# A change to a kernel

A Trainium2 kernel in Tile for eight cores. Each change is traced through the code before it is run; then its result is given, and at the end why.

## The inputs

From the reference program:

~~~python
D_MODEL = 1024
BATCH = 1
SEQ = 256
DEPTH = 2
N_MEM = 256
EPS = 1e-6
NEG = -1e30
NSA_HEAD_DIM = 64
NSA_HEADS = (D_MODEL // 2) // NSA_HEAD_DIM
NSA_KV_GROUPS = 2
NSA_Q_WIDTH = NSA_HEADS * NSA_HEAD_DIM
NSA_KV_WIDTH = NSA_KV_GROUPS * NSA_HEAD_DIM
L_CMP = 32
D_CMP = 16
CMP_HIDDEN = 2 * NSA_HEAD_DIM
L_SLC = 64
N_SLC_SEL = 16
WINDOW = 512
Q_BLOCK = 128
FORCE_BONUS = 1.0e3
SGU_WIDTH = D_MODEL // 4
SGU_GROUPS = 4
SGU_CHUNK = 128
POOL_WIDTH = D_MODEL // 4
POOL_WINDOWS = (2, 4, 8, 16)
N_BRANCH = 3
IN_SPLITS = (NSA_Q_WIDTH, 6 * NSA_KV_WIDTH, 3 * NSA_HEADS, 2 * SGU_WIDTH, POOL_WIDTH, N_BRANCH * D_MODEL)
IN_WIDTH = NSA_Q_WIDTH + 6 * NSA_KV_WIDTH + 3 * NSA_HEADS + 2 * SGU_WIDTH + POOL_WIDTH + N_BRANCH * D_MODEL
XA_HEADS = 4
XA_HEAD_DIM = 128
XA_WIDTH = XA_HEADS * XA_HEAD_DIM
PEER_HEADS = 8
PEER_KEYS = 128
PEER_EXPERTS = PEER_KEYS * PEER_KEYS
PEER_QDIM = 128
PEER_TOPK = 16
PEER_BLOCK = 128
kernel_name = "hybrid_nsa_sgu_pool_peer_block"
~~~

## The kernel

This version passes the check below. Parts that the changes do not touch are left out, as marked.

~~~python
from concourse import bass, mybir
from concourse.kernels.custom_comms.mesh import (
    tile_mesh_allgather_device,
    tile_mesh_alltoall_device,
)
BF = mybir.dt.bfloat16
F16 = mybir.dt.float16
F32 = mybir.dt.float32
U32 = mybir.dt.uint32
A = mybir.ActivationFunctionType
O = mybir.AluOpType
AX = mybir.AxisListType.X
GROUPS = [list(range(8))]
# ... lines 14 to 26 left out
def kernel(tc, ins, outs):
    nc = tc.nc
    V, S, P, T, Y = nc.vector, nc.scalar, nc.gpsimd, nc.tensor, nc.sync
# ... lines 30 to 34 left out
    with tc.sbuf_pool(name="const", bufs=1) as cp, tc.sbuf_pool(name="wts", bufs=1) as wp, \
            tc.sbuf_pool(name="act", bufs=1) as ap, tc.sbuf_pool(name="wk", bufs=2) as kp, \
            tc.psum_pool(name="ps", bufs=1) as pp:
        def ps(shape, dt=F32, tag="a", bufs=None):
            return pp.tile(shape, dt, name="ps_" + tag, tag=tag, bufs=bufs or {"a": 3, "tr": 2, "s": 3}[tag])
# ... lines 40 to 42 left out
        xsrc = ins["x"][0].rearrange("(a p) d -> p a d", p=128)
        Y.dma_start(out=xn[:, 0, :], in_=xsrc[:, 0, :])
        S.dma_start(out=xn[:, 1, :], in_=xsrc[:, 1, :])
        rowsm = cp.tile([16, 128], BF, name="rowsm")
        S.dma_start(out=rowsm[:], in_=ins["mix_norm"].rearrange("l (k p) -> (l k) p", p=128))
        S.preload_act_table_set(LNEXP)
        W = {}
        def load_win(l, after=None):
# ... lines 51 to 53 left out
            if after is not None:
                P.tensor_copy(w[0:1, 0, 0:1], after)
            src = ins["w_in"][l].rearrange("(k p) c -> p k c", p=128)
            def ld(eng, o, n, col):
                eng.dma_start(out=w[:, :, o:o + n], in_=src[:, :, bass.ds(col, n)])
# ... lines 59 to 80 left out
        def load_merge(l):
# ... lines 82 to 84 left out
            src = ins["w_in"][l].rearrange("(k p) c -> p k c", p=128)
# ... lines 86 to 90 left out
        idf = cp.tile([128, 128], F32, name="idf")
        P.memset(idf[:], 1.0)
        P.affine_select(out=idf[:], in_=idf[:], pattern=[[-1, 128]], compare_op=O.is_equal, fill=0.0, base=0, channel_multiplier=1)
        idb = cp.tile([128, 128], BF, name="idb")
        P.memset(idb[:], 1.0)
        P.affine_select(out=idb[:], in_=idb[:], pattern=[[-1, 128]], compare_op=O.is_equal, fill=0.0, base=0, channel_multiplier=1)
        rows = cp.tile([128, 128], BF, name="rows")
        rows2 = cp.tile([64, 128], BF, name="rows2")
        V.memset(rows[:], 0.0)
        S.dma_start(out=rows[68:70, 0:64], in_=ins["nsa_q_norm"][:, :])
        S.dma_start(out=rows[68:70, 64:128], in_=ins["nsa_q_norm"][:, :])
        S.dma_start(out=rows[70:72, :], in_=ins["nsa_k_norm"][:, 1:3, :].rearrange("l a d -> l (a d)"))
        ones = cp.tile([128, 128], F32, name="ones")
        V.memset(ones[:], 1.0)
        eps = cp.tile([128, 1], F32, name="eps")
        V.memset(eps[:], 1e-6)
# ... lines 107 to 116 stand in the diff
        def rstd_from(out, in_, n):
            S.activation(out=out, in_=in_, func=A.Ln, bias=eps[0:out.shape[0], 0:1], scale=1.0 / n)
            return S.activation(out=out, in_=out, func=A.Exp, scale=-0.5)
        H = ap.tile([128, 8, 2, 256], F16, name="H0", tag="H")
        s0 = wp.tile([128, 2048], F32, name="s0", tag="pqB")
        s1_ = wp.tile([128, 2048], F32, name="s1", tag="pqA")
        st = cp.tile([128, 4], F32, name="st")
        junk = s1_[:, 0:1024]
        def warm(n, tag="s"):
            p = ps([128, 4, 128], tag=tag)
            for _ in range(n):
                T.matmul(p[:], lhsT=idb[:], rhs=bc(idb[:], 1, 4), start=True, stop=True)
        def x0_stage():
# ... lines 130 to 133 left out
            for k4 in range(2):
                p = ps([128, 4, 256], BF, tag="tr")
# ... lines 136 to 139 left out
            pt = ps([128, 16], BF, tag="s")
            T.transpose(pt[:], rowsm[:], idb[0:16, 0:16])
            V.tensor_copy(colsm[:], pt[:])
            rstd_from(st[:, 0:2], st[:, 0:2], 1024)
            D = s1_[:, 1024:1280]
            for a in range(2):
                V.tensor_scalar(D[:, a * 128:a * 128 + 128], idf[:], st[:, a:a + 1], None, O.mult)
            warm(4)
            pr = ps([128, 256], tag="s")
            T.matmul(pr[:], lhsT=ones[:], rhs=D, start=True, stop=True)
            R = s1_[:, 1280:1536]
            V.tensor_copy(R, pr[:])
            for k in range(8):
                hk = s0[:, 256 * k:256 * k + 256]
                V.scalar_tensor_tensor(hk, xT[k // 4][:, k % 4, :], colsm[:, k:k + 1], R, O.mult, O.mult)
                S.activation(out=H[:, k, 0, :], in_=hk, func=A.Copy)
                (V if k % 2 else P).tensor_tensor(H[:, k, 1, :], hk, H[:, k, 0, :], O.subtract)
        bones = cp.tile([128, 128], F32, name="bones")
        V.memset(bones[:], 0.0)
        V.memset(bones[0:64, 0:64], 1.0)
        V.memset(bones[64:128, 64:128], 1.0)
        onesb = cp.tile([1, 64], BF, name="onesb")
        V.memset(onesb[:], 1.0)
        mneg = cp.tile([128, 128], BF, name="mneg")
        V.memset(mneg[:], 0.0)
        cneg = cp.tile([128, 2, 15], BF, name="cneg")
        V.memset(cneg[:], 0.0)
        cmask = cp.tile([128, 2, 15], F32, name="cmask")
        V.memset(cmask[:], 1.0)
# ... lines 169 to 179 stand in the diff
        onesB = cp.tile([128, 128], BF, name="onesB")
        P.tensor_copy(onesB[:], ones[:])
        bonesB = cp.tile([128, 128], BF, name="bonesB")
        P.tensor_copy(bonesB[:], bones[:])
        m0_.__exit__(None, None, None)
        idh = cp.tile([128, 128], F16, name="idh")
        iota_i = cp.tile([128, 128], mybir.dt.int32, name="iota_i")
        iob = cp.tile([128, 128], BF, name="iob")
        self_ = cp.tile([128, 32], F32, name="self")
        selh = cp.tile([128, 32], F16, name="selh")
        mblk = cp.tile([128, 4], F32, name="mblk")
        sel16 = cp.tile([128, 16], F16, name="sel16")
        mb16 = cp.tile([128, 4, 16], F16, name="mb16")
# ... lines 193 to 196 left out
        def late_consts():
            V.tensor_copy(idh[:], idf[:])
            P.iota(iota_i[:], pattern=[[1, 128]], base=0, channel_multiplier=0)
            V.tensor_copy(iob[:], iota_i[:])
            V.tensor_copy(self_[:], idf[:, 0:32])
            for h in range(1, 4):
                V.tensor_tensor(self_[:], self_[:], idf[:, 32 * h:32 * h + 32], O.add)
            V.tensor_copy(selh[:], self_[:])
            V.tensor_reduce(out=mblk[:], in_=idf[:].rearrange("p (h t) -> p h t", h=4), axis=AX, op=O.add)
            with nc.allow_low_precision("zeros and ones"):
                V.tensor_reduce(out=sel16[:], in_=idf[:].rearrange("p (r t) -> p t r", t=16), axis=AX, op=O.add)
# ... lines 208 to 214 left out
        cols = cp.tile([128, 128], F32, name="cols")
        cols2 = cp.tile([128, 64], F32, name="cols2")
        qg = cp.tile([128, 4], F32, name="qg")
        G_MIX, G_XA, G_MEM, G_FFN = 0, 16, 32, 48
        def col(i):
            return cols[:, i:i + 1]
        xo = ap.tile([32, 1024], BF, name="xo", tag="PO")
        P.dma_start(out=xo[:], in_=ins["x"][0, bass.ds(rq * 32, 32), :])
        X = ap.tile([128, 8, 32], F32, name="X")
        def late_cols():
            pt = ps([128, 128], BF, tag="tr")
            T.transpose(pt[:], rows[:], idb[:])
            V.tensor_copy(cols[:], pt[:])
            pt = ps([128, 64], BF, tag="tr")
            T.transpose(pt[:], rows2[:], idb[0:64, 0:64])
            V.tensor_copy(cols2[:], pt[:])
            V.tensor_scalar(qg[:, 0:2], cols[:, 68:70], 0.125, None, O.mult)
            V.tensor_scalar(qg[:, 2:4], cols[:, 64:66], 128 ** -0.5, None, O.mult)
        def x_own():
            p = ps([128, 8, 32], BF, tag="tr")
            for k in range(8):
                T.transpose(p[:, k, :], xo[:, k * 128:k * 128 + 128], idb[0:32, 0:32])
            V.tensor_copy(X[:], p[:])
        pre = {}
        def pin(ins_, after):
            tc.add_manual_dep(ins_.ins, after.ins.name,
                              mybir.DependencyInfo(mybir.DependencyClass.NoSync, mybir.DependencyReason.DATA), reason="order")
        def split(hi, lo, src, tmp_src=None):
            V.tensor_copy(hi, src)
            if lo is not None:
                V.tensor_tensor(lo, src, hi, O.subtract)
        def gelu(out, src_ps, shape, tag):
            p, n = shape
            t = kp.tile([128, 320], F32, name="g_t", tag="g_t")[0:p, 0:n]
            S.activation(out=t, in_=src_ps, func=A.Square)
            V.scalar_tensor_tensor(t, t, 1.0 / C_GELU, src_ps, O.add, O.mult)
            V.tensor_scalar(t, t, -25.0 / C_GELU, None, O.max)
            S.activation(out=t, in_=t, func=A.Exp, scale=-S_GELU * C_GELU)
# ... lines 253 to 264 stand in the diff
            else:
                for k in range(8):
                    T.matmul(p[:], lhsT=onesB[:], rhs=sq[:, k, :], start=k == 0, stop=k == 7)
            xg = kp.tile([128, 8, 32], F32, name="n_xg", tag="n_xg", bufs=1)
            V.tensor_tensor(xg[:], x, bc(gain, 2, 32), O.mult)
            r = kp.tile([128, 32], F32, name="n_r", tag="n_r")
            last = rstd_from(r[:], p[:], 1024)
            if lo is None:
                V.tensor_tensor(hi, xg[:], bc(r[:], 1, 8), O.mult)
            else:
                V.tensor_tensor(xg[:], xg[:], bc(r[:], 1, 8), O.mult)
                split(hi, lo, xg[:])
            return last
        def load_a(l):
# ... lines 279 to 284 left out
            for c in range(2):
                w1 = ins["cmp_w1"][l, c]
# ... lines 287 to 290 left out
            Y.dma_start(out=c2[:], in_=ins["cmp_w2"][l].rearrange("c e d -> e c d"))
            W["cmp2"] = c2
            sw = wp.tile([128, 128], BF, name="sguw", tag="sguw")
            Y.dma_start(out=sw[:], in_=ins["sgu_w"][l, bass.ds(r // 2, 1), :, :].rearrange("a t s -> (a t) s"))
            W["sguw"] = sw
            sb = wp.tile([1, 128], BF, name="sgub", tag="sgub")
            Y.dma_start(out=sb[:], in_=ins["sgu_b"][l, bass.ds(r // 2, 1), :])
            W["sgub"] = sb
            gb = wp.tile([128, 2, 64], BF, name="sgugb", tag="sgugb")
            Y.dma_start(out=gb[:, 0, :], in_=ins["sgu_ln_g"][l, bass.ds((r // 2) * 64, 64)].partition_broadcast(128))
            Y.dma_start(out=gb[:, 1, :], in_=ins["sgu_ln_b"][l, bass.ds((r // 2) * 64, 64)].partition_broadcast(128))
            W["sgugb"] = gb
            pw = wp.tile([128, 64], BF, name="poolw", tag="poolw")
            Y.dma_start(out=pw[64:128, :], in_=ins["pool_w"][l, bass.ds(r // 2, 1), :, :].rearrange("a c d -> (a c) d"))
            W["poolw"] = pw
            la = wp.tile([128, 12, 128], BF, name="lift", tag="lift")
            Y.dma_start(out=la[0:64, 0:8, :], in_=ins["lift_a"][l].rearrange("(h p) c -> p h c", p=64)[:, :, bass.ds(r * 128, 128)])
            Y.dma_start(out=la[0:64, 8:12, :], in_=ins["lift_b"][l].rearrange("(h p) c -> p h c", p=64)[:, :, bass.ds(r * 128, 128)])
            Y.dma_start(out=la[64:128, 0:4, :], in_=ins["lift_c"][l].rearrange("(h p) c -> p h c", p=64)[:, :, bass.ds(r * 128, 128)])
            W["lift"] = la
        def load_b(l, after=None):
            big = wp.tile([128, 16384], BF, name="bigB", tag="B32")
            if after is not None:
                P.tensor_copy(big[0:1, 0:1], after)
            o = 0
            for nm, src, kk, n in (("wo", "w_out", 8, 1024), ("xq", "xa_wq", 8, 512), ("xo", "xa_wo", 4, 1024)):
                t = big[:, o:o + kk * n].rearrange("p (k c) -> p k c", k=kk)
                o += kk * n
                W[nm] = t
                v = ins[src][l].rearrange("(k p) c -> p k c", p=128)
                for k in range(0, kk, 4):
                    Y.dma_start(out=t[:, k:k + 4, :], in_=v[:, k:k + 4, :])
        def load_c(l, half):
            t = wp.tile([128, 4, 1024], BF, name="pq", tag="pqA" if half else "pqB")
            Y.dma_start(out=t[:], in_=ins["peer_wq"][l].rearrange("(k p) c -> p k c", p=128)[:, 4 * half:4 * half + 4, :])
            W["pq", half] = t
            if half:
                kn = wp.tile([128, 128], BF, name="pkn", tag="pkn")
                Y.dma_start(out=kn[:, 0:64], in_=ins["peer_keys1"][l])
                Y.dma_start(out=kn[:, 64:128], in_=ins["peer_keys2"][l])
                W["pkn"] = kn
        KVR = {}
        memT = {}
        def mem_load():
            r = pid_of(Y)
            mn = kp.tile([128, 1024], BF, name="mn", tag="un", bufs=2)
            Y.dma_start(out=mn[:], in_=ins["mem"][0, bass.ds((r % 2) * 128, 128), :])
            memT["mn"] = mn
        def mem_prep():
# ... lines 340 to 344 left out
            V.tensor_scalar(mh, mn[:], st[:, 3:4], None, O.mult)
            m = ap.tile([128, 8, 128], F32, name="memT")
            for k in range(0, 8, 2):
                p = ps([128, 256], tag="tr")
                for j in range(2):
                    T.transpose(p[:, j * 128:j * 128 + 128], mh[:, (k + j) * 128:(k + j + 1) * 128], idf[:])
                S.activation(out=m[:, k:k + 2, :], in_=p[:].rearrange("p (a b) -> p a b", a=2), func=A.Copy)
            memT["m"] = m
        def kv_load(l):
# ... lines 354 to 356 left out
            for i, nm in enumerate(("xa_wk", "xa_wv")):
                Y.dma_start(out=wkv[:, i], in_=ins[nm][l].rearrange("(k p) c -> p k c", p=128)[:, :, bass.ds((r // 2) * 128, 128)])
        def kv_mh(l):
            np_ = 2 if l == 0 else 1
            m = memT["m"]
            mh = ap.tile([128, 8, 2, 128], F16, name="mhT", tag="PO")
            g = bc(cols[:, G_MEM + 8 * l:G_MEM + 8 * l + 8], 2, 128)
            if np_ == 2:
                mg_ = kp.tile([128, 1024], F32, name="mscr", tag="un", bufs=2)
                mg = mg_[:].rearrange("p (k t) -> p k t", k=8)
                P.tensor_tensor(mg, m[:], g, O.mult)
                P.tensor_copy(mh[:, :, 0, :], mg)
                P.tensor_tensor(mh[:, :, 1, :], mg, mh[:, :, 0, :], O.subtract)
            else:
                P.tensor_tensor(mh[:, :, 0, :], m[:], g, O.mult)
            memT["mh"] = mh
        def kv_prep(l):
            np_ = 2 if l == 0 else 1
            DT = F32 if l == 0 else F16
            wkv = memT[l]
            mh = memT["mh"]
            pk = ps([128, 128], tag="s")
            pv = ps([128, 128], tag="s")
            n = 8 * np_
            for i in range(n):
                k, j = divmod(i, np_)
                T.matmul(pk[:], lhsT=wkv[:, 0, k, :], rhs=mh[:, k, j, :], start=i == 0, stop=i == n - 1)
# ... lines 384 to 402 stand in the diff
            UT["ut"] = big[:].rearrange("p (a k e) -> p a k e", a=16, k=8)
        UN = {}
        def u_dma(l, b):
            un = kp.tile([128, 2, 1024], BF, name="un", tag="un", bufs=2)
            Y.dma_start(out=un[:], in_=ins["peer_u"][l, b * 256:(b + 1) * 256, :].rearrange("(a p) d -> p a d", p=128))
            UN[b] = un
        def u_block(l, b):
            ut = UT["ut"]
            un = UN[b]
            for j in range(2):
                a = 2 * b + j
                p = ps([128, 8, 128], BF, tag="tr")
                for k in range(8):
                    T.transpose(p[:, k, :], un[:, j, k * 128:(k + 1) * 128], idb[:])
                V.tensor_copy(ut[:, a, 0:4], p[:, 0:4])
                S.activation(out=ut[:, a, 4:8], in_=p[:, 4:8], func=A.Copy)
            if b + 2 < 8:
                u_dma(l, b + 2)
        def load_v(l, after):
            big = wp.tile([128, 16384], BF, name="bigV", tag="B32")
            vt = big[:].rearrange("p (a d) -> p a d", a=16)
            P.tensor_copy(vt[0:1, 0, 0:1], after)
            for a in range(0, 16, 4):
                Y.dma_start(out=vt[:, a:a + 4, :], in_=ins["peer_v"][l, a * 128:(a + 4) * 128, :].rearrange("(a p) d -> p a d", p=128))
# ... lines 427 to 433 stand in the diff
                n = 8 * np_
                for i in range(n):
                    k, j = divmod(i, np_)
                    if hsrc is None:
                        rhs = H[:, k, j, :] if l == 0 else Hr[:, :, k, :]
                    else:
                        rhs = hsrc[:, k, j, :]
                    T.matmul(out, lhsT=lhsT(k), rhs=rhs, start=i == 0, stop=i == n - 1)
            def hmm_nat(out, hsrc, lo, hi, rhs):
                n = 8 * np_
                for i in range(n):
                    k, j = divmod(i, np_)
                    T.matmul(out, lhsT=hsrc[:, k, j, lo:hi], rhs=rhs(k), start=i == 0, stop=i == n - 1)
            def headnorm(pz, gain, name):
                sq = kp.tile([128, 256], SQ, name="h_sq", tag="h_sq", bufs=2)
                S.activation(out=sq[:], in_=pz[:], func=A.Square)
                p2 = ps([128, 256], tag="s")
                T.matmul(p2[:], lhsT=BON[:], rhs=sq[:], start=True, stop=True)
                r = kp.tile([128, 256], F32, name="h_r", tag="h_r", bufs=2)
                rstd_from(r[:], p2[:], 64)
                o = ap.tile([128, 256], DT, name=name, tag=name)
                V.scalar_tensor_tensor(o[:], pz[:], gain, r[:], O.mult, O.mult)
# ... lines 456 to 458 left out
            pq = ps([128, 256], tag="a")
            pk = ps([128, 256], tag="a")
            prs = [ps([128, 256], tag="a"), ps([128, 256], tag="s")]
            def first(k):
                for t, o in ((pq, 0), (pk, 384), (prs[0], 128), (prs[1], 256)):
# ... lines 464 to 467 left out
                warm(8)
            for k in range(8):
                first(k)
            if l == 0:
                late_cols()
                late_consts()
                x_own()
            def fill(n):
                if l == 1:
                    warm(n, "tr")
            OP = ap.tile([128, np_, 384], F16, name="OP", tag="OP")
# ... lines 479 to 485 stand in the diff
                hmm_nat(pv[:], H, a * 128, a * 128 + 128, lambda k: w[:, k, 512:643])
                V.tensor_copy(vsw[:, a], pv[:, 0:128].rearrange("p (a b) -> p a b", a=2))
                V.tensor_scalar(gat[:, a, :], pv[:, 128:131], -80.0, None, O.max)
            qn = headnorm(pq, qg[:, l:l + 1], "qn")
            kn = headnorm(pk, col(70 + l), "kn")
            Xc = []
            for c in range(2):
                raw = kp.tile([128, 256], F32, name="raw", tag="raw", bufs=2)
                S.activation(out=raw[:], in_=prs[c][:], func=A.Copy)
                xc = ap.tile([128, np_, 16, 15], F16, name=f"xc{c}", tag=f"xc{c}")
                xf = kp.tile([128, 16, 15], F32, name="xf", tag="xf", bufs=1)
# ... lines 497 to 511 left out
            hi = slice(64, 128)
            wsum = ap.tile([128, 5, 272], F32, name="wsum", tag="scr12")
            P.memset(wsum[hi, :, 0:16], 0.0)
            S.activation(out=wsum[hi, 4, 16:272], in_=pp_[hi, :], func=A.Copy)
            prev = 4
            rp = pid_of(P)
            for i in range(4):
                d = 1 << i
                P.tensor_tensor(wsum[hi, i, 16:272], wsum[hi, prev, 16:272], wsum[hi, prev, 16 - d:272 - d], O.add)
                prev = i
            dsel = kp.tile([128, 256], F32, name="dsel", tag="dsel", bufs=1)
            ws_ = wsum[hi, bass.ds(rp // 2, 1), 16:272].rearrange("p a b -> p (a b)")
            P.tensor_scalar(dsel[hi], ws_, iwin[hi, bass.ds(rp // 2, 1)], None, O.mult)
            P.tensor_tensor(dsel[hi, 0:16], wsum[hi, bass.ds(rp // 2, 1), 16:32].rearrange("p a b -> p (a b)"),
                            icnt[hi, bass.ds(rp // 2, 1), :].rearrange("p a b -> p (a b)"), O.mult)
            dh = kp.tile([128, 2, 256], F16, name="dh", tag="dh", bufs=1)
            if np_ == 2:
                P.tensor_tensor(dsel[hi], dsel[hi], wsum[hi, 4, 16:272], O.subtract)
                P.tensor_copy(dh[hi, 0], dsel[hi])
# ... lines 531 to 537 stand in the diff
                nk = 128 * (a + 1)
                pS = ps([128, 256], tag="s")
                T.matmul(pS[:, 0:nk], lhsT=qn[sl, a * 128:a * 128 + 128], rhs=kn[sl, 0:nk], start=True, stop=False)
# ... lines 541 to 557 stand in the diff
                    V.tensor_copy(PT[b][:], pt[:])
            G3 = ap.tile([128, 3, 256], F32, name="G3", tag="G3")
            def gate(n):
                pg = ps([128, 256], tag="a")
                hmm(pg[:], lambda k: W["mg"][:, k, 128 * n:128 * n + 128])
                V.tensor_scalar(G3[:, n, :], pg[:], -40.0, None, O.max)
            if l == 0:
                warm(2)
            score(0, 0)
            fill(4)
            score(0, 1)
            hid = []
            for c in range(2):
                ph = ps([128, 15], tag="s")
                n = 16 * np_
                for i in range(n):
                    a, j = divmod(i, np_)
                    T.matmul(ph[:], lhsT=W["cmp1"][:, c, a, :], rhs=Xc[c][:, j, a, :], start=i == 0, stop=i == n - 1)
                hg = kp.tile([128, 15], F32, name="hg", tag="hg")
                gelu(hg[:], ph[:], (128, 15), "c")
                hd = kp.tile([128, 2, 15], F16, name="hd", tag=f"hd{c}")
                split(hd[:, 0], hd[:, 1] if np_ == 2 else None, hg[:])
                hid.append(hd)
            pvg = ps([128, 320], tag="a")
            hmm_nat(pvg[:], Hc, 0, 128, lambda k: w[:, k, 644:964])
            fill(3)
            score(1, 0)
            pc = ps([64, 15], tag="s")
            for j in range(np_):
                T.matmul(pc[:], lhsT=W["cmp2"][:, 0, :], rhs=hid[0][:, j, :], start=j == 0, stop=j == np_ - 1)
# ... lines 588 to 594 stand in the diff
            S.activation(out=sq[:], in_=pc[:], func=A.Square)
            p2 = ps([64, 15], tag="s")
            T.matmul(p2[:], lhsT=bones[0:64, 0:64], rhs=sq[:], start=True, stop=True)
            rc = kp.tile([64, 15], F32, name="c_r", tag="c_r")
            rstd_from(rc[:], p2[:], 64)
            kc = kp.tile([64, 15], DT, name="kc", tag="kc")
            V.scalar_tensor_tensor(kc[:], pc[:], cols[0:64, 72 + l:73 + l], rc[:], O.mult, O.mult)
            def cmp_scores():
                pcs = ps([128, 2, 15], tag="s")
                for a in range(2):
                    T.matmul(pcs[:, a, :], lhsT=qn[0:64, a * 128:a * 128 + 128], rhs=kc[:], start=True, stop=False)
                    T.matmul(pcs[:, a, :], lhsT=idb[:], rhs=cneg[:, a, :], start=False, stop=True)
                mc = kp.tile([128, 2], F32, name="mc", tag="mc")
                V.tensor_reduce(out=mc[:], in_=pcs[:], axis=AX, op=O.max)
                ce = kp.tile([128, 2, 15], F32, name="ce", tag="ce")
                V.tensor_tensor(ce[:], pcs[:], bc(mc[:], 2, 15), O.subtract)
                S.activation(out=ce[:], in_=ce[:], func=A.Exp)
                V.tensor_tensor(ce[:], ce[:], cmask[:], O.mult)
                V.tensor_reduce(out=mc[:], in_=ce[:], axis=AX, op=O.add)
# ... lines 614 to 620 stand in the diff
                cw_ = cmp_scores()
            pu = ps([64, 128], tag="a")
            hmm(pu[:], lambda k: w[:, k, 964:1028], Hc)
            vg = ap.tile([128, 320], F32, name="vg", tag="vg")
            gelu(vg[:], pvg[:], (128, 320), "v")
            bs = kp.tile([128, 6], F32, name="bs", tag="bs")
            V.bn_stats(out=bs[:], in_=vg[:, 0:256])
            mv = kp.tile([128, 2], F32, name="mv", tag="mv")
            V.bn_aggr(out=mv[:], in_=bs[:])
            rl = kp.tile([128, 1], F32, name="rl", tag="rl")
            rstd_from(rl[:], mv[:, 1:2], 1)
            vn = kp.tile([128, 64], F32, name="vn", tag="vn")
            V.tensor_scalar(vn[:], vg[:, 256:320], mv[:, 0:1], rl[:, 0:1], O.subtract, O.mult)
            V.tensor_tensor(vn[:], vn[:], W["sgugb"][:, 0, :], O.mult)
            V.tensor_tensor(vn[:], vn[:], W["sgugb"][:, 1, :], O.add)
            vh = kp.tile([128, 2, 64], F16, name="vh", tag="vh")
# ... lines 637 to 639 left out
            if l == 0:
                cw_ = cmp_scores()
            trans(0)
            if l == 0:
                mem_prep()
                kv_mh(0)
            gate(0)
            pt = ps([128, 128], BF, tag="tr")
            T.transpose(pt[:], W["sguw"][:], idb[:])
            swT = kp.tile([128, 128], BF, name="swT", tag="swT", bufs=1)
            V.tensor_copy(swT[:], pt[:])
            P.affine_select(out=swT[:], in_=swT[:], pattern=[[1, 128]], compare_op=O.is_ge, fill=0.0, base=0, channel_multiplier=-1)
# ... lines 652 to 661 stand in the diff
            for j in range(np_):
                T.matmul(pm[:], lhsT=vh[:, j, :], rhs=swT[:], start=False, stop=j == np_ - 1)
            V.tensor_tensor(ug[:], ug[:], pm[:], O.mult)
            split(OP[0:64, 0, 256:384], OP[0:64, 1, 256:384] if np_ == 2 else None, ug[:])
            py = ps([128, 256], tag="s")
            for j in range(np_):
                T.matmul(py[hi], lhsT=W["poolw"][hi, :], rhs=dh[hi, j, :], start=j == 0, stop=j == np_ - 1)
            V.tensor_scalar(dsel[hi], py[hi], cols[hi, 74 + l:75 + l], None, O.mult)
            split(OP[hi, 0, 0:256], OP[hi, 1, 0:256] if np_ == 2 else None, dsel[hi])
            po = ps([64, 256], tag="a")
            T.matmul(po[:], lhsT=vc[:], rhs=PTc[:], start=True, stop=False)
            for b in range(2):
                T.matmul(po[:], lhsT=vsw[:, 0, b, :], rhs=PT[b][:, 0:256], start=False, stop=False)
                T.matmul(po[:, 128:256], lhsT=vsw[:, 1, b, :], rhs=PT[b][:, 256:384], start=False, stop=b == 1)
            split(OP[0:64, 0, 0:256], OP[0:64, 1, 0:256] if np_ == 2 else None, po[:])
            OA = ap.tile([128, 8, np_, 384], F16, name="OA", tag="scr12")
            tile_mesh_allgather_device(tc, OA[:].rearrange("p r j f -> p r (j f)"), OP[:].rearrange("p j f -> p (j f)"),
                                       "R p f -> S p R f", replica_groups=GROUPS)
            def sig(n0, n1):
                g = G3[:, n0:n1, :]
                pin(S.activation(out=g, in_=g, func=A.Exp, scale=-1.0), PE_["last"])
# ... lines 683 to 705 left out
            V.tensor_tensor(ms[:], pl[:], G3[:, 0, :], O.mult)
# ... lines 707 to 712 left out
            V.tensor_tensor(mt[:], pl[:], G3[:, 1, :], O.mult)
# ... lines 714 to 718 left out
            V.tensor_tensor(mt[:], pl[:], G3[:, 2, :], O.mult)
            V.tensor_tensor(ms[:], ms[:], mt[:], O.add)
            MP = ap.tile([128, 8, np_, 32], F16, name="MP", tag="MP")
            m3 = ms[:].rearrange("p (r t) -> p r t", r=8)
            split(MP[:, :, 0, :], MP[:, :, 1, :] if np_ == 2 else None, m3)
            MR = ap.tile([128, 8, np_, 32], F16, name="MR", tag="MR")
            tile_mesh_alltoall_device(tc, MR[:].rearrange("p r j t -> p r (j t)"), MP[:].rearrange("p r j t -> p r (j t)"),
                                      replica_groups=GROUPS)
# ... lines 727 to 730 left out
            def proj(wt, nk, src):
                po = ps([128, 8, 32], tag="s")
                n = nk * np_
                for dc in range(8):
                    for i in range(n):
                        k, j = divmod(i, np_)
                        T.matmul(po[:, dc, :], lhsT=wt[:, k, dc * 128:dc * 128 + 128], rhs=src(k, j), start=i == 0, stop=i == n - 1)
                V.tensor_tensor(X[:], X[:], po[:], O.add)
            proj(W["wo"], 8, lambda k, j: MR[:, k, j, :])
            hx = kp.tile([128, 2, 8, 32], F16, name="hx", tag="hx", bufs=1)
            norm_T(X[:], cols[:, G_XA + 8 * l:G_XA + 8 * l + 8], hx[:, 0], hx[:, 1] if np_ == 2 else None)
            u_block(l, 2)
            u_block(l, 3)
            pq = ps([128, 4, 32], tag="s")
            n = 8 * np_
            for h in range(4):
                for i in range(n):
                    k, j = divmod(i, np_)
                    T.matmul(pq[:, h, :], lhsT=W["xq"][:, k, h * 128:h * 128 + 128], rhs=hx[:, j, k, :], start=i == 0, stop=i == n - 1)
            sq = kp.tile([128, 128], SQ, name="xq_sq", tag="kv_sq", bufs=1)
            S.activation(out=sq[:], in_=pq[:].rearrange("p a b -> p (a b)"), func=A.Square)
            p2 = ps([128, 128], tag="s")
            T.matmul(p2[:], lhsT=ON[:], rhs=sq[:], start=True, stop=True)
            rx = kp.tile([128, 128], F32, name="xq_r", tag="kv_r", bufs=1)
            rstd_from(rx[:], p2[:], 128)
            xq = kp.tile([128, 128], DT, name="xqn", tag="xqn", bufs=1)
            V.scalar_tensor_tensor(xq[:], pq[:].rearrange("p a b -> p (a b)"), qg[:, 2 + l:3 + l], rx[:], O.mult, O.mult)
            u_block(l, 4)
            kvr = KVR[l]
# ... lines 760 to 795 stand in the diff
            ms_.__exit__(None, None, None)
            gl = S.preload_act_table_set(GELU)
            pin(gl, last_r)
            pqw = [W["pq", 0], W["pq", 1]]
# ... lines 800 to 811 stand in the diff
            for b in range(2):
                p_ = ps([128, 2, 128], tag="s")
                sl = slice(64 * b, 64 * b + 64)
                for hh in range(2):
                    T.matmul(p_[:, hh, :], lhsT=q[sl, hh * 128:hh * 128 + 128], rhs=kT[sl, :], start=True, stop=True)
                if b == 0:
                    V.tensor_copy(S12[:, :, b, :], p_[:])
                else:
                    S.activation(out=S12[:, :, b, :], in_=p_[:], func=A.Copy)
            V12 = kp.tile([128, 2, 2, 16], F32, name="V12", tag="V12")
            I12 = kp.tile([128, 2, 2, 16], U32, name="I12", tag="I12")
# ... lines 823 to 845 left out
            Dall = kp.tile([128, 3, 2, 16], F16, name="Dall", tag="Dall", bufs=1)
# ... lines 847 to 856 left out
            P.tensor_tensor(eq0[:], eq0[:], bc(I12f[:, :, 0, :], 2, 16), O.mult)
            V.tensor_scalar(rk[:, 2], ci[:], 12, None, O.bitwise_and)
            V.tensor_scalar(rk[:, 3], ci[:], 3, None, O.bitwise_and)
            V.scalar_tensor_tensor(rkf[:, 1], ci[:], 64.0, rk[:, 2], O.is_lt, O.mult)
            V.tensor_tensor(rkf[:, 1], rkf[:, 1], rk[:, 3], O.add)
            eq1 = eq_of(1)
            V.tensor_tensor(eq1[:], eq1[:], bc(I12f[:, :, 1, :], 2, 16), O.mult)
# ... lines 864 to 867 left out
            act = ap.tile([128, 2, 16, 8, 16], F16, name="act", tag="scr12")
            def scores(a):
                nonlocal gl
                pu = ps([128, 2, 256], tag="a")
                for j in range(2):
                    for k in range(8):
                        T.matmul(pu[:, j, :], lhsT=ut[:, a + j, k, :], rhs=HF[:, :, k, :], start=k == 0, stop=k == 7)
# ... lines 875 to 889 left out
            V.tensor_tensor(Dall[:, 2], wv[:], bc(ws[:], 2, 16), O.mult)
            Db = kp.tile([128, 6, 4, 16], F16, name="Db", tag="Db", bufs=1)
            V.tensor_tensor(Db[:], bc(Dall[:].rearrange("p q h k -> p (q h) k"), 2, 4), bc(mb16[:], 1, 6), O.mult)
# ... lines 893 to 903 left out
            P.tensor_scalar(nB[:, 0], AB[:, 1, :], -1.0, None, O.mult)
            P.tensor_scalar(nB[:, 1], AB[:, 2, :], -1.0, None, O.mult)
            scores(10)
            scores(12)
            if l == 1:
                Xh = kp.tile([128, 8, 32], F16, name="Xh", tag="hm", bufs=1)
                V.tensor_copy(Xh[:], X[:])
                pY = [ps([48, 512], tag="tr") for _ in range(2)]
                for h2 in range(2):
                    for k in range(8):
                        o = 128 * (k % 4)
                        T.matmul(pY[k // 4][32 * h2:32 * h2 + 16, o:o + 128], lhsT=Xh[:, k, 16 * h2:16 * h2 + 16], rhs=idh[:],
                                 start=k % 4 == 0, stop=False)
            Gt = ap.tile([128, 2, 8, 16, 16], F16, name="Gt", tag="kvr")
            GR = ap.tile([128, 2, 8, 16, 16], F16, name="GR", tag="H")
            def weigh(h2):
                for a in range(0, 16, 4):
                    x_ = act[:, h2, a:a + 4]
                    i_ = V.tensor_tensor(x_, x_, GR[:, h2, :, a:a + 4, :].rearrange("p r a t -> p a r t"), O.mult)
                return i_
            lastcp = None
            for t4 in range(0, 32, 4):
                hf2 = t4 // 16
                pg = ps([128, 4, 128], tag="s")
                for t in range(t4, t4 + 4):
                    oa = kp.tile([128, 128], F16, name="oa", tag="oa", bufs=6)
                    At, Bt, Wt = AB[:, 0, t:t + 1], AB[:, 1, t:t + 1], AB[:, 2, t:t + 1]
                    V.tensor_scalar(oa[:], iob[:], At, None, O.is_equal)
                    if t % 4 == 1 or t % 8 == 7:
                        ob = kp.tile([128, 128], F16, name="obp", tag="obp", bufs=3)
                        P.tensor_scalar(ob[:], iob[:], Bt, Wt, O.is_equal, O.mult)
                    elif t % 4 == 2 and t % 16 != 14:
                        ob = kp.tile([128, 128], F16, name="oba", tag="oba", bufs=3)
                        S.activation(out=ob[:], in_=iob[:], func=A.Abs, bias=nB[:, 0, t:t + 1])
                        S.activation(out=ob[:], in_=ob[:], func=A.Relu, bias=Wt, scale=nB[:, 1, t:t + 1])
                    else:
                        ob = kp.tile([128, 128], F16, name="ob", tag="ob", bufs=3)
                        V.tensor_scalar(ob[:], iob[:], Bt, Wt, O.is_equal, O.mult)
                    T.matmul(pg[:, t - t4, :], lhsT=ob[:], rhs=oa[:], start=True, stop=True)
                lastcp = S.activation(out=Gt[:, hf2].rearrange("p r a t -> p t (r a)")[:, t4 % 16:t4 % 16 + 4, :], in_=pg[:], func=A.Copy)
                if t4 % 16 == 12:
                    tile_mesh_alltoall_device(tc, GR[:, hf2].rearrange("p r a t -> p r (a t)"), Gt[:, hf2].rearrange("p r a t -> p r (a t)"),
                                              replica_groups=GROUPS)
# ... lines 947 to 961 left out
            PO = ap.tile([128, 2, 1024], F16, name="PO", tag="PO")
            PR = ap.tile([128, 2, 1024], F16, name="PR", tag="x4")
            for h2 in range(2):
                for c in range(2):
                    pv = ps([128, 512], tag="a")
                    for a in range(16):
                        T.matmul(pv[:], lhsT=act[:, h2, a].rearrange("p r t -> p (r t)"), rhs=vt[:, a, 512 * c:512 * c + 512], start=a == 0, stop=a == 15)
                    S.activation(out=PO[:, h2, 512 * c:512 * c + 256], in_=pv[:, 0:256], func=A.Copy)
                    pin(V.tensor_copy(PO[:, h2, 512 * c + 256:512 * c + 512], pv[:, 256:512]), wl)
                tile_mesh_alltoall_device(tc, PR[:, h2], PO[:, h2], "R (S t) d -> S (R t) d", {"t": 16}, replica_groups=GROUPS)
            for h2 in range(2):
                if l == 0:
# ... lines 974 to 976 left out
                    xs = X[:, :, 16 * h2:16 * h2 + 16]
                    V.tensor_tensor(xs, xs, pf[:], O.add)
                else:
# ... lines 980 to 985 left out
                    tile_mesh_allgather_device(tc, Yr[:], yt[:], "R t d -> S (R t) d", replica_groups=GROUPS)
# ... lines 987 to 993 left out
        layer(0, H, X)
        hm = kp.tile([128, 8, 32], F16, name="hm", tag="hm", bufs=1)
        norm_T(X[:], colsm[:, 8:16], hm[:], None, )
        H1r = ap.tile([128, 8, 8, 32], F16, name="H1r", tag="PO")
        tile_mesh_allgather_device(tc, H1r[:].rearrange("p r k t -> p r (k t)"), hm[:].rearrange("p k t -> p (k t)"),
                                   "R p f -> S p R f", replica_groups=GROUPS)
        H1 = ap.tile([128, 8, 1, 256], F16, name="H1", tag="H")
# ... lines 1001 to 1004 left out
        layer(1, H1, X, H1r)
        sp_.__exit__(None, None, None)
~~~

## The check

Each version is built for the chip and then run in the instruction-level simulator with its race detector on. The run must end, and the outputs must be finite and agree with the reference within bounds. A version can fail by a data race, a semaphore race, a deadlock, NaN or inf, wrong values, a read of memory that it has not written, or a refusal by the build. The simulator fills memory that was never written with NaN and refuses most reads of bytes that still belong to an earlier tile. Tile gives a tile its slot at its first write; tiles of one tag take their slots in the order in which the code first writes them, while other ready work may be reordered; a deadlock over slots is found when the kernel is built.

## Change 1, to the kernel above

~~~diff
--- before.py
+++ after.py
@@ -107,10 +107,15 @@
         one1 = cp.tile([128, 1], F32, name="one1")
         V.memset(one1[:], 1.0)
         for i, nm in ((1, "xa_norm"), (2, "mem_norm"), (3, "ffn_norm")):
-            P.dma_start(out=rows[16 * i:16 * i + 16, :], in_=ins[nm].rearrange("l (k p) -> (l k) p", p=128))
-        P.dma_start(out=rows[64:66, :], in_=ins["xa_q_norm"][:, :])
-        P.dma_start(out=rows[66:68, :], in_=ins["xa_k_norm"][:, :])
-        P.dma_start(out=rows[72:74, 0:64], in_=ins["nsa_k_norm"][:, 0, :])
+            S.dma_start(out=rows[16 * i:16 * i + 16, :], in_=ins[nm].rearrange("l (k p) -> (l k) p", p=128))
+        S.dma_start(out=rows[64:66, :], in_=ins["xa_q_norm"][:, :])
+        S.dma_start(out=rows[66:68, :], in_=ins["xa_k_norm"][:, :])
+        S.dma_start(out=rows[72:74, 0:64], in_=ins["nsa_k_norm"][:, 0, :])
+        for l in range(2):
+            for c in range(2):
+                i = (l * 2 + c) * 16
+                S.dma_start(out=rows2[i:i + 16, :].rearrange("a (b d) -> a b d", b=2),
+                            in_=ins["cmp_pe"][l, c].rearrange("(b a) d -> a b d", b=2))
         rq = pid_of(P)
         P.dma_start(out=rows[74:76, 64:128], in_=ins["pool_scale"][:, bass.ds((rq // 2) * 64, 64)])
         dup_win()
@@ -169,11 +174,6 @@
         colsm = cp.tile([128, 16], F32, name="colsm")
         x0_stage()
         dup_sgu()
-        for l in range(2):
-            for c in range(2):
-                i = (l * 2 + c) * 16
-                P.dma_start(out=rows2[i:i + 16, :].rearrange("a (b d) -> a b d", b=2),
-                            in_=ins["cmp_pe"][l, c].rearrange("(b a) d -> a b d", b=2))
         P.affine_select(out=mneg[:], in_=mneg[:], pattern=[[-1, 128]], compare_op=O.is_ge, fill=NEG, base=0, channel_multiplier=1)
         P.affine_select(out=cneg[:], in_=cneg[:], pattern=[[128, 2], [-16, 15]], compare_op=O.is_ge, fill=NEG, base=-31, channel_multiplier=1)
         P.affine_select(out=cmask[:], in_=cmask[:], pattern=[[128, 2], [-16, 15]], compare_op=O.is_ge, fill=0.0, base=-31, channel_multiplier=1)
@@ -253,12 +253,13 @@
             S.activation(out=t, in_=t, func=A.Ln, bias=one1[0:p, 0:1])
             S.activation(out=t, in_=t, func=A.Exp, scale=-1.0)
             V.tensor_tensor(out, src_ps, t, O.mult)
-        def norm_T(x, gain, hi, lo):
-            d = F32 if lo is not None else BF
+        def norm_T(x, gain, hi, lo, exact=False):
+            exact = exact or lo is not None
+            d = F32 if exact else BF
             sq = kp.tile([128, 8, 32], d, name="n_sq", tag="n_sq", bufs=1)
             S.activation(out=sq[:], in_=x, func=A.Square)
             p = ps([128, 32], tag="s")
-            if lo is not None:
+            if exact:
                 s1 = kp.tile([128, 32], F32, name="n_s1", tag="n_s1", bufs=1)
                 V.tensor_reduce(out=s1[:], in_=sq[:].rearrange("p k t -> p t k"), axis=AX, op=O.add)
                 T.matmul(p[:], lhsT=ones[:], rhs=s1[:], start=True, stop=True)
@@ -384,19 +385,19 @@
             for i in range(n):
                 k, j = divmod(i, np_)
                 T.matmul(pv[:], lhsT=mh[:, k, j, :], rhs=wkv[:, 1, k, :], start=i == 0, stop=i == n - 1)
-            kv = ap.tile([128, 2, 128], DT, name="kvp", tag="kvp")
-            V.tensor_copy(kv[:, 1, :], pv[:])
+            nk = 256 if l == 0 else 128
+            kv = ap.tile([128, nk + 128], F16, name="kvp", tag="kvp")
+            V.tensor_copy(kv[:, nk:], pv[:])
             sq = kp.tile([128, 128], F32, name="kv_sq", tag="kv_sq", bufs=1)
             S.activation(out=sq[:], in_=pk[:], func=A.Square)
             p2 = ps([128, 128], tag="s")
             T.matmul(p2[:], lhsT=ones[:], rhs=sq[:], start=True, stop=True)
             rs = kp.tile([128, 128], F32, name="kv_r", tag="kv_r", bufs=1)
             rstd_from(rs[:], p2[:], 128)
-            V.scalar_tensor_tensor(kv[:, 0, :], pk[:], col(66 + l), rs[:], O.mult, O.mult)
-            kvr = ap.tile([128, 8, 2, 128], DT, name="kvr", tag="kvr1" if l else "kvr")
-            tile_mesh_allgather_device(tc, kvr[:].rearrange("p r a b -> p r (a b)"), kv[:].rearrange("p a b -> p (a b)"),
-                                       "R p f -> S p R f", replica_groups=GROUPS)
-            KVR[l] = kvr
+            V.scalar_tensor_tensor(kv[:, 0:nk].bitcast(DT), pk[:], col(66 + l), rs[:], O.mult, O.mult)
+            kvr = ap.tile([128, 8, nk + 128], F16, name="kvr", tag="kvr1" if l else "kvr")
+            tile_mesh_allgather_device(tc, kvr[:], kv[:], "R p f -> S p R f", replica_groups=GROUPS)
+            KVR[l] = ([kvr[:, r, 0:nk].bitcast(DT) for r in range(8)], [kvr[:, r, nk:] for r in range(8)])
         UT = {}
         def u_alloc(l):
             big = wp.tile([128, 16384], BF, name="bigU", tag="A32")
@@ -427,7 +428,7 @@
             UT["vt"] = vt
         def layer(l, H, X, Hr=None):
             np_ = 2 if l == 0 else 1
-            DT, ident, SQ, BON, ON = (F32, idf, F32, bones, ones) if l == 0 else (F16, idh, BF, bonesB, onesB)
+            DT, SQ, BON, ON = (F32, F32, bones, ones) if l == 0 else (F16, BF, bonesB, onesB)
             w = W["in"]
             rv = pid_of(V)
             def hmm(out, lhsT, hsrc=None):
@@ -479,7 +480,7 @@
             P.memset(OP[64:128, :, 256:384], 0.0)
             Hc = ap.tile([128, 8, np_, 128], F16, name="Hc", tag="h4")
             V.tensor_copy(Hc[:], H[:, :, 0:np_, bass.ds((rv % 2) * 128, 128)])
-            vsw = ap.tile([128, 2, 2, 64], DT, name="vsw", tag="vsw")
+            vsw = ap.tile([128, 2, 2, 64], F16, name="vsw", tag="vsw")
             gat = ap.tile([128, 2, 3], F32, name="gat", tag="gat")
             def nat_v(a):
                 pv = ps([128, 131], tag="a")
@@ -531,7 +532,7 @@
                 P.tensor_tensor(dh[hi, 1], dsel[hi], dh[hi, 0], O.subtract)
             else:
                 P.tensor_tensor(dh[hi, 0], dsel[hi], wsum[hi, 4, 16:272], O.subtract)
-            PT = [ap.tile([128, 384], DT, name=f"pt{b}", tag=f"pt{b}") for b in range(2)]
+            PT = [ap.tile([128, 384], F16, name=f"pt{b}", tag=f"pt{b}") for b in range(2)]
             PE_ = {}
             def score(b, a):
                 sl = slice(64 * b, 64 * b + 64)
@@ -541,17 +542,17 @@
                 T.matmul(pS[:, a * 128:nk], lhsT=idb[:], rhs=mneg[:], start=False, stop=True)
                 m = kp.tile([128, 3], F32, name="sm", tag="sm", bufs=4)
                 V.tensor_reduce(out=m[:, 0:1], in_=pS[:, 0:nk], axis=AX, op=O.max, negate=True)
-                pe_ = kp.tile([128, 256], DT, name="pe_", tag="pe_", bufs=3)
+                pe_ = kp.tile([128, 256], F16, name="pe_", tag="pe_", bufs=3)
                 S.activation(out=pe_[:, 0:nk], in_=pS[:, 0:nk], func=A.Exp, bias=m[:, 0:1], accum_out=m[:, 1:2])
                 V.reciprocal(m[:, 2:3], m[:, 1:2])
                 V.tensor_scalar(pe_[:, 0:nk], pe_[:, 0:nk], m[:, 2:3], gat[:, a, 1 + b:2 + b], O.mult, O.mult)
                 PE_[b, a] = pe_
             def trans(b):
-                pt = ps([128, 384], DT, tag="tr")
+                pt = ps([128, 384], F16, tag="tr")
                 for a in range(2):
                     for k in range(a + 1):
                         o = a * 128 if k == 0 else 256
-                        T.transpose(pt[:, o:o + 128], PE_[b, a][:, k * 128:k * 128 + 128], ident[:])
+                        T.transpose(pt[:, o:o + 128], PE_[b, a][:, k * 128:k * 128 + 128], idh[:])
                 if b == 0:
                     PE_["last"] = S.activation(out=PT[b][:], in_=pt[:], func=A.Copy)
                 else:
@@ -588,7 +589,7 @@
             pvc = ps([15, 64], tag="s")
             for j in range(np_):
                 T.matmul(pvc[:], lhsT=hid[1][:, j, :], rhs=W["cmp2"][:, 1, :], start=j == 0, stop=j == np_ - 1)
-            vc = kp.tile([15, 64], DT, name="vc", tag="vc", bufs=1)
+            vc = kp.tile([15, 64], F16, name="vc", tag="vc", bufs=1)
             V.tensor_copy(vc[:], pvc[:])
             score(1, 1)
             sq = kp.tile([64, 15], F32, name="c_sq", tag="c_sq")
@@ -614,7 +615,7 @@
                 V.tensor_scalar(mc[:], mc[:], 1e-30, None, O.max)
                 V.reciprocal(mc[:], mc[:])
                 V.tensor_tensor(mc[:], mc[:], gat[:, :, 0], O.mult)
-                cw_ = kp.tile([128, 2, 15], DT, name="cw_", tag="cw_")
+                cw_ = kp.tile([128, 2, 15], F16, name="cw_", tag="cw_")
                 V.tensor_tensor(cw_[:], ce[:], bc(mc[:], 2, 15), O.mult)
                 return cw_
             if l == 1:
@@ -652,10 +653,10 @@
             trans(1)
             if l == 1:
                 gate(1)
-            ptc = ps([15, 256], DT, tag="tr")
+            ptc = ps([15, 256], F16, tag="tr")
             for a in range(2):
-                T.transpose(ptc[:, a * 128:a * 128 + 128], cw_[:, a, :], ident[:])
-            PTc = kp.tile([15, 256], DT, name="PTc", tag="PTc", bufs=1)
+                T.transpose(ptc[:, a * 128:a * 128 + 128], cw_[:, a, :], idh[:])
+            PTc = kp.tile([15, 256], F16, name="PTc", tag="PTc", bufs=1)
             V.tensor_copy(PTc[:], ptc[:])
             pm = ps([64, 128], tag="s")
             T.matmul(pm[:], lhsT=onesb[:], rhs=W["sgub"][:], start=True, stop=False)
@@ -760,36 +761,36 @@
             pS = ps([128, 256], tag="s")
             for h in range(4):
                 for m in range(2):
-                    T.matmul(pS[32 * h:32 * h + 32, m * 128:m * 128 + 128], lhsT=xq[:, 32 * h:32 * h + 32], rhs=kvr[:, 2 * h + m, 0, :],
+                    T.matmul(pS[32 * h:32 * h + 32, m * 128:m * 128 + 128], lhsT=xq[:, 32 * h:32 * h + 32], rhs=kvr[0][2 * h + m],
                              start=True, stop=True)
             m = kp.tile([128, 3], F32, name="xm", tag="sm", bufs=4)
             V.tensor_reduce(out=m[:, 0:1], in_=pS[:], axis=AX, op=O.max, negate=True)
-            pe_ = kp.tile([128, 256], DT, name="xpe", tag="pe_", bufs=3)
+            pe_ = kp.tile([128, 256], F16, name="xpe", tag="pe_", bufs=3)
             S.activation(out=pe_[:], in_=pS[:], func=A.Exp, bias=m[:, 0:1], accum_out=m[:, 1:2])
             V.reciprocal(m[:, 2:3], m[:, 1:2])
             V.tensor_scalar(pe_[:], pe_[:], m[:, 2:3], None, O.mult)
             u_block(l, 5)
-            pt = ps([128, 2, 128], DT, tag="tr")
+            pt = ps([128, 2, 128], F16, tag="tr")
             for a in range(2):
-                T.transpose(pt[:, a, :], pe_[:, a * 128:a * 128 + 128], ident[:])
-            xpt = kp.tile([128, 2, 128], DT, name="xpt", tag="xpt", bufs=1)
+                T.transpose(pt[:, a, :], pe_[:, a * 128:a * 128 + 128], idh[:])
+            xpt = kp.tile([128, 2, 128], F16, name="xpt", tag="xpt", bufs=1)
             V.tensor_copy(xpt[:], pt[:])
             u_block(l, 6)
             pt = ps([128, 128], BF, tag="tr")
             T.transpose(pt[:], W["pkn"][:], idb[:])
-            kT = kp.tile([128, 128], DT, name="kT", tag="kT", bufs=1)
+            kT = kp.tile([128, 128], F16, name="kT", tag="kT", bufs=1)
             S.activation(out=kT[:], in_=pt[:], func=A.Copy)
             po = ps([128, 4, 32], tag="s")
             for h in range(4):
                 for a in range(2):
-                    T.matmul(po[:, h, :], lhsT=kvr[:, 2 * h + a, 1, :], rhs=xpt[:, a, h * 32:h * 32 + 32], start=a == 0, stop=a == 1)
+                    T.matmul(po[:, h, :], lhsT=kvr[1][2 * h + a], rhs=xpt[:, a, h * 32:h * 32 + 32], start=a == 0, stop=a == 1)
             xoh = kp.tile([128, 2, 4, 32], F16, name="xoh", tag="xoh", bufs=1)
             split(xoh[:, 0], xoh[:, 1] if np_ == 2 else None, po[:])
             proj(W["xo"], 4, lambda k, j: xoh[:, j, k, :])
-            hf = kp.tile([128, 2, 8, 32], F16, name="hf", tag="hf", bufs=1)
-            last_r = norm_T(X[:], cols[:, G_FFN + 8 * l:G_FFN + 8 * l + 8], hf[:, 0], hf[:, 1] if np_ == 2 else None)
+            hf = kp.tile([128, 8, 32], F16, name="hf", tag="hf", bufs=1)
+            last_r = norm_T(X[:], cols[:, G_FFN + 8 * l:G_FFN + 8 * l + 8], hf[:], None, l == 0)
             HF = ap.tile([128, 8, 8, 32], F16, name="HF", tag="h4")
-            tile_mesh_allgather_device(tc, HF[:].rearrange("p r k t -> p r (k t)"), hf[:, 0].rearrange("p k t -> p (k t)"),
+            tile_mesh_allgather_device(tc, HF[:].rearrange("p r k t -> p r (k t)"), hf[:].rearrange("p k t -> p (k t)"),
                                        "R p f -> S p R f", replica_groups=GROUPS)
             u_block(l, 7)
             load_v(l, HF[0:1, 0, 0, 0:1])
@@ -800,12 +801,10 @@
             if l == 0:
                 load_a(1)
             pq = ps([128, 8, 32], tag="s")
-            n = 8 * np_
             for h in range(8):
-                for i in range(n):
-                    k, j = divmod(i, np_)
-                    T.matmul(pq[:, h, :], lhsT=pqw[k // 4][:, k % 4, h * 128:h * 128 + 128], rhs=hf[:, j, k, :], start=i == 0, stop=i == n - 1)
-            q = kp.tile([128, 256], DT, name="rq", tag="rq", bufs=1)
+                for k in range(8):
+                    T.matmul(pq[:, h, :], lhsT=pqw[k // 4][:, k % 4, h * 128:h * 128 + 128], rhs=hf[:, k, :], start=k == 0, stop=k == 7)
+            q = kp.tile([128, 256], F16, name="rq", tag="rq", bufs=1)
             V.tensor_copy(q[:, 0:128], pq[:, 0:4, :].rearrange("p a b -> p (a b)"))
             S.activation(out=q[:, 128:256], in_=pq[:, 4:8, :].rearrange("p a b -> p (a b)"), func=A.Copy)
             S12 = ap.tile([128, 2, 2, 128], F32, name="S12", tag="S12")
~~~

### Trace

1. The diff, hunk by hunk.
- Constants: the `rows` loads for `xa_norm`, `mem_norm`, `ffn_norm`, `xa_q_norm`, `xa_k_norm`, `nsa_k_norm` go from `P` to `S`; the four `rows2` loads go from `P` after `dup_sgu()` to `S` before `rq = pid_of(P)`.
- `norm_T` gains `exact`.
- `kv_prep`: `kvp` becomes F16 `[128, nk + 128]`, `kvr` F16 `[128, 8, nk + 128]`, K seen through `.bitcast(DT)`; `KVR[l]` becomes a pair of lists.
- `layer`: `ident` goes; `vsw`, `pt0/pt1`, `pe_`, `vc`, `cw_`, `PTc`, `xpe`, `xpt`, `kT`, `rq` and the transpose tiles on "tr" become F16 in both layers.
- Cross attention reads `kvr[0][..]` and `kvr[1][..]`.
- `hf` becomes `[128, 8, 32]`, and the peer query loop takes 8 terms instead of `8 * np_`.

2. Rows DMAs. The zero fill `V.memset(rows[:], 0.0)` comes first in the code, and `S` already loads `rows[68:70]` and `rows[70:72]` behind it. The new ranges are 16:32, 32:48, 48:64, 64:66, 66:68 and 72:74 columns 0:64. The remaining `P` load writes 74:76 columns 64:128. No two overlap, and each is ordered after the memset by a tracked write-after-write. The reader is `T.transpose(pt[:], rows[:], idb[:])` in `late_cols`, later in the code, so Tile waits on every queue.

3. Rows2 DMAs. i takes 0, 16, 32, 48, so partitions 0 to 63 are all filled. Destination `[16, 2, 64]`; source `(b a) d -> a b d` from 32 by 64 gives `[16, 2, 64]`. The destination keeps partitions in dim 0, and the b step is 64 elements inside the row. Does the `S` queue refuse a cast? The Trainium skill says a cast during DMA is SWDGE only. The input dtypes are not printed, but `S` and `Y` already load `mix_norm`, both NSA norms, `sgu_ln_g` and `cmp_w2` into BF tiles. `nsa_k_norm` itself is loaded by `S` in the same hunk's neighbourhood. Nothing printed shows F32 for `cmp_pe`. `rows2` has its own slot in a one-buffer constant pool, so an earlier first write cannot block another tile.

4. `norm_T`. Three cases:
- `hx` at l=0 has `lo` set: `exact` true, F32, as before.
- `hf` at l=0: `lo` None, `exact` true; `sq` F32, `s1` `[128, 32]`, `lhsT=ones` F32 against `s1` F32, and then the `lo is None` branch writes `hi` directly in F16.
- `hx` and `hf` at l=1 and `hm`: `exact` false, BF `sq` with `onesB`.
Dtypes match in each matmul. All output elements of `hf` are written by one multiply.

5. `kv` layout. l=0: nk=256, row 384 F16 = 768 bytes. `kv[:, 0:256].bitcast(F32)` is 128 F32, bytes 0 to 511; V fills elements 256 to 383, bytes 512 to 767. Both are written before the gather. For r, `kvr` starts at 768·r: r=0 0, r=3 2304, r=7 5376, all multiples of 4, so the F32 view is element-aligned. l=1: nk=128, 512-byte rows, bitcast F16 to F16. The "kvr" slot is shared with `Gt` at 8192 bytes; the new tile is 6144, so the slot does not grow. "kvp" falls from 1024 to 768.

6. Gather operands: `kvr[:]` is `[128, 8, 384]`, `kv[:]` is `[128, 384]`, the same ranks as the former rearranged views. The transfer is now typed F16 while two thirds of its bytes are F32 words. Could a copy alter them? Both ends are F16, so there is no cast, and a plain DMA is a byte copy. A second question: the low half of an F32 word read as F16 has exponent 31 about once in 32, so NaN patterns are in the staging bytes. No arithmetic instruction reads those bytes as F16; the K matmul takes `kvr[0][2 * h + m]`, the F32 view. Whether a checker looks at a copy's elements by the copy's dtype is not shown. This stays a risk, not a finding.

7. Cross attention. The index `2 * h + m` runs 0, 1, ... 7 over eight list entries, each `[128, 128]`. Scores at l=0: `xq` is DT = F32, K is F32. Output: `kvr[1][2 * h + a]` F16 `[128, 128]` against `xpt` F16. `kvr = KVR[l]` is the printed fetch, and all printed uses take the pair.

8. Transposes. `idh` is first written by `V.tensor_copy(idh[:], idf[:])` in `late_consts`, called at l=0 right after `first(k)` and before `trans(0)`. So layer 0's new read finds it written. The input, identity and output are all F16. The Trainium skill warns that 2-byte PE transposes write in pairs as 4-byte words: widths are 128 at column offsets 0, 128, 256, unit step, so each pair is an aligned word. `ptc` has 15 partitions and 128 columns per transpose, also even. `pt` is 768 bytes, one bank.

9. PSUM writes by V or S in F16? None: `trans`, `xpt`, `PTc` and `kT` read PSUM and write SBUF. Narrow reads at element alignment are legal.

10. Attention sums. `po` accumulates `vc`·`PTc` (F16, F16), then `vsw`·`PT[b]` (F16, F16). Start is on the first, stop at b=1 on the last half, unchanged. `pt0` columns 0:128 and 128:256 come from k=0, 256:384 from a=1, k=1, so all 384 are written. `accum_out` stays F32 in `m`.

11. Peer query. k runs 0..7; `pqw[k // 4][:, k % 4, ...]` BF with `hf[:, k, :]` `[128, 32]` F16. start at 0, stop at 7. `q` and `kT` are both F16. `hf` has no printed reader with the old index; the gather now takes `hf[:]` as `[128, 256]` against `HF` rows of 256. Lines 823 to 867 are partly unprinted, so a stale `ident` or `n` there cannot be checked.

12. Numeric effect at l=0. Probabilities at most 1 rounded to 11 bits give an error near 5e-4 relative. The larger worry is the peer selection: the low half of `hf` is dropped and `q` is rounded, so the top 16 may swap near ties. `HF`, which feeds the expert scores, already carried only the high half, and swapped candidates at the edge have close scores and hence close, small weights. Queries and keys of `qn`, `kn`, `kc`, `xq` and K stay F32. F16 range is not in danger: `kT` is a copy of keys and softmax outputs are bounded. The bound of the check is not printed, so some risk remains.

13. Weighing. No ordering, space or legality fault was found. The riskiest new access is the F32 K carried in an F16 gather; it is closed for values by `kvr[:, r, 0:nk].bitcast(DT)`, which reads back the same bytes at aligned offsets. Next is the reduced precision of layer 0's expert selection. The forecast is that the version passes, with non-finite detection on the copy and wrong values as the leftover risks.

Verdict before the run: it passes the check (chance of passing: 66 in 100).

### Result

The version produced NaN or inf.

~~~text
concourse.bass_interp.WorkerFailure: Worker process crashed during simulation: 2 (exit code 1), 4 (exit code 1), 5 (exit code 1), 7 (exit code 1)
Worker 2 raised bass_rust.NonfiniteError: kvp_947 has 465 nan elements, 0.946044921875%
(The other workers' errors are in this exception's `raised`, and on stderr.)
~~~

## Trying a fix

Step 6 named this risk. `kvp` at layer 0 holds 128 × 384 = 49152 F16 elements, and 465 of them are 0.946 percent. The 16384 low halves of K's F32 words predict about 512. The carrier must therefore be typed `DT`, with V as the bitcast part.

~~~diff
--- before.py
+++ after.py
@@ -386,7 +386,7 @@
                 k, j = divmod(i, np_)
                 T.matmul(pv[:], lhsT=mh[:, k, j, :], rhs=wkv[:, 1, k, :], start=i == 0, stop=i == n - 1)
-            nk = 256 if l == 0 else 128
-            kv = ap.tile([128, nk + 128], F16, name="kvp", tag="kvp")
-            V.tensor_copy(kv[:, nk:], pv[:])
+            nv = 64 if l == 0 else 128
+            kv = ap.tile([128, 128 + nv], DT, name="kvp", tag="kvp")
+            V.tensor_copy(kv[:, 128:].bitcast(F16), pv[:])
             sq = kp.tile([128, 128], F32, name="kv_sq", tag="kv_sq", bufs=1)
             S.activation(out=sq[:], in_=pk[:], func=A.Square)
@@ -395,8 +395,8 @@
             rs = kp.tile([128, 128], F32, name="kv_r", tag="kv_r", bufs=1)
             rstd_from(rs[:], p2[:], 128)
-            V.scalar_tensor_tensor(kv[:, 0:nk].bitcast(DT), pk[:], col(66 + l), rs[:], O.mult, O.mult)
-            kvr = ap.tile([128, 8, nk + 128], F16, name="kvr", tag="kvr1" if l else "kvr")
+            V.scalar_tensor_tensor(kv[:, 0:128], pk[:], col(66 + l), rs[:], O.mult, O.mult)
+            kvr = ap.tile([128, 8, 128 + nv], DT, name="kvr", tag="kvr1" if l else "kvr")
             tile_mesh_allgather_device(tc, kvr[:], kv[:], "R p f -> S p R f", replica_groups=GROUPS)
-            KVR[l] = ([kvr[:, r, 0:nk].bitcast(DT) for r in range(8)], [kvr[:, r, nk:] for r in range(8)])
+            KVR[l] = ([kvr[:, r, 0:128] for r in range(8)], [kvr[:, r, 128:].bitcast(F16) for r in range(8)])
         UT = {}
         def u_alloc(l):
~~~

A pair of finite F16 values never forms a non-finite F32 word, because eight exponent ones would contain the upper half's five. K is plain F32, so every word of the gather is finite. Rows stay 768 bytes at layer 0 and 512 at layer 1, and V's view keeps 128 elements. The leftover risk is a later fault that this early stop hid, chiefly wrong values from the rounded peer query at layer 0. Chance of passing: 85 in 100.

The patched version passed the check.

The run confirms that typing the carrier `DT` removes the non-finite elements; that layer 0's rounded peer query stays within bounds is confirmed for these inputs alone, and the patched version was not run on a chip. "The carrier must therefore be typed `DT`" is too strong: separate F32 and F16 gathers would also serve. The patch only quiets the check, since the same bytes travel. It gives up nothing of the change, and no other printed place needs mending.

## Why change 1 failed

The message shows that this simulator tests a tile's elements in the dtype in which it is declared and handed on, whatever view wrote them. Before the change `kvp` and `kvr` were `DT`, so layer 0's keys were written and gathered as F32.

On a chip the gather without a cast copies bytes and the matmul reads the keys back as F32, so only the checker objects (not run).

The trace in hindsight. Step 6 reached the cause and gave it too little weight. It closed on "No arithmetic instruction reads those bytes as F16" and filed the matter as "a risk, not a finding". It left open whether a copy's source is tested in the copy's dtype, and then weighed the matter as though it were not. The check as printed names NaN or inf among its failures without exempting data in transit. Multiplying the odds by the number of low halves was the missing move: it gives a near certainty under an F16 read.

Step 13 lists non-finite detection on the copy as a leftover risk but weighs it too lightly again: "closed for values by `kvr[:, r, 0:nk].bitcast(DT)`" answers what the matmul receives, not what the copy reads. Step 5's byte offsets and alignment hold. Step 12's precision worry is not this failure, and the patched version passed with that reduced precision.

To carry over. When F32 data is packed into a tile declared F16 and moved by a DMA or gather under that type, count the low half-words: this simulator tests the elements in that dtype. Finite F16 pairs carried in an F32 tile cannot form NaN or inf.
